# A change to a kernel

A Trainium2 kernel in raw Bass. Each change is traced through the code before it is run; then its result is given, and at the end why.

## The inputs

From the reference program:

~~~python
D_MODEL = 2048
BATCH = 1
SEQ = 512
DEPTH = 1
DEC_BATCH = 8
DEC_SEQ = 1
PAST_LEN = 512
PAGE_SIZE = 128
ATTN_HEADS = 8
ATTN_HEAD_DIM = 128
IDX_HEADS = 16
IDX_HEAD_DIM = 64
TOPK_MAX = 256
Q_BLOCK = 128
RET_HEADS = 8
RET_DK = 128
RET_DV = 128
RET_CHUNK = 128
ROPE_BASE = 10000.0
D_FF = 4 * D_MODEL
EPS = 1e-6
MIX_WIDTH = ATTN_HEADS * ATTN_HEAD_DIM + RET_HEADS * RET_DV
PROJ_SPLITS = (ATTN_HEADS * ATTN_HEAD_DIM, ATTN_HEAD_DIM, ATTN_HEAD_DIM,
               IDX_HEADS * IDX_HEAD_DIM, IDX_HEAD_DIM, IDX_HEADS,
               RET_HEADS * RET_DK, RET_HEADS * RET_DK, RET_HEADS * RET_DV, RET_HEADS * RET_DV)
PROJ_WIDTH = sum(PROJ_SPLITS)
kernel_name = 'dsa_retention_parallel_hybrid_step'
_drawn_inputs = setup_inputs
def setup_inputs(seed: int = 0) -> dict:
    key = jax.random.key(seed)
    ks = jax.random.split(key, 17)
    n_pages = PAST_LEN // PAGE_SIZE
    used = DEC_BATCH * n_pages
    n_pool = used + max(1, used // 4)
    f32 = jnp.float32
    gamma = 1.0 - jnp.exp2(-5.0 - jnp.arange(RET_HEADS, dtype=f32))
    ret_std = jnp.sqrt(1.0 / (1.0 - gamma ** 2)) * (RET_DK ** -0.5)
    page_table = jax.random.permutation(ks[6], n_pool)[:used].reshape(DEC_BATCH, n_pages).astype(jnp.int32)
    return {
        'x_prompt': jax.random.normal(ks[0], (BATCH, SEQ, D_MODEL), f32),
        'x_sample': jax.random.normal(ks[1], (DEC_BATCH, DEC_SEQ, D_MODEL), f32),
        'cache_k': jax.random.normal(ks[2], (n_pool, PAGE_SIZE, ATTN_HEAD_DIM), f32),
        'cache_v': jax.random.normal(ks[3], (n_pool, PAGE_SIZE, ATTN_HEAD_DIM), f32),
        'cache_idx_k': jax.random.normal(ks[4], (n_pool, PAGE_SIZE, IDX_HEAD_DIM), f32),
        'state_ret': jax.random.normal(ks[5], (DEC_BATCH, RET_HEADS, RET_DK, RET_DV), f32) * ret_std[None, :, None, None],
        'page_table': page_table,
        'norm1_g': 1.0 + 0.02 * jax.random.normal(ks[7], (D_MODEL,), f32),
        'w_in': jax.random.normal(ks[8], (D_MODEL, PROJ_WIDTH), f32) * (D_MODEL ** -0.5),
        'idx_k_norm_g': 1.0 + 0.02 * jax.random.normal(ks[9], (IDX_HEAD_DIM,), f32),
        'idx_k_norm_b': 0.02 * jax.random.normal(ks[10], (IDX_HEAD_DIM,), f32),
        'w_out': jax.random.normal(ks[11], (MIX_WIDTH, D_MODEL), f32) * (MIX_WIDTH ** -0.5),
        'norm2_g': 1.0 + 0.02 * jax.random.normal(ks[12], (D_MODEL,), f32),
        'w_up': jax.random.normal(ks[13], (D_MODEL, D_FF), f32) * (D_MODEL ** -0.5),
        'w_down': jax.random.normal(ks[14], (D_FF, D_MODEL), f32) * (D_FF ** -0.5),
        'final_norm_g': 1.0 + 0.02 * jax.random.normal(ks[15], (D_MODEL,), f32),
    }
def setup_inputs(seed=0):
    import zlib
    import numpy as np
    out = dict(_drawn_inputs(seed))
    spreads = {}
    factors = {'norm2_g': 3.364, 'final_norm_g': 2.733}
    for name, (base, spread) in spreads.items():
        noise = np.random.default_rng([zlib.crc32(name.encode()), seed]).standard_normal(out[name].shape)
        drawn = base * np.exp(spread * noise) if base else spread * noise
        out[name] = __import__('jax').numpy.asarray(drawn.astype(out[name].dtype))
    for name, factor in factors.items():
        out[name] = (out[name] * factor).astype(out[name].dtype)
    return out
~~~

## The kernel

This version passes the check below. Parts that the changes do not touch are left out, as marked.

~~~python
from contextlib import ExitStack, contextmanager
import concourse.bass as bass
from concourse import mybir
P = 128
D = 2048
KT = D // P
NP_, NS = 512, 8
T = NP_ + NS
HT = T // 2
QB = NP_ // P
NH = 8
IH, ID = 16, 64
TOPK = 128
PAGES = 4
CL = PAGES * P
CW = CL + 2
DFF = 4 * D
CH = 8
NCHUNK = DFF // (CH * P)
EPS = 1e-6
MASKED = -1e30
TAKEN = -3.0e38
OFF_QA, OFF_KA, OFF_VA, OFF_QI = 0, 1024, 1152, 1280
OFF_KI, OFF_QR, OFF_KR, OFF_VR, OFF_GR = 2304, 2384, 3408, 4432, 5456
KIWI = ID + IH
RING = 4
TILE_QI, TILE_QA, TILE_HEAD, TILE_OUT, TILE_MLP = 3, 11, 19, 51, 67
TAKEN0 = 2
UNITS = 2 * TILE_MLP + NCHUNK * (2 * CH + KT)
F32, F32R, BF16, I32 = mybir.dt.float32, mybir.dt.float32r, mybir.dt.bfloat16, mybir.dt.int32
ALU = mybir.AluOpType
ACT = mybir.ActivationFunctionType
X = mybir.AxisListType.X
def unit_of(tile):
    return 2 * tile
class Chain:
    def __init__(self, eng, sem):
        self.eng, self.sem, self.n, self.at = eng, sem, 0, 0
    def __call__(self, ins):
        ins.then_inc(self.sem, 1)
        self.n += 1
        self.eng.wait_ge(self.sem, self.at + self.n)
    @contextmanager
    def loop(self, count, per):
        at, n = self.at, self.n
        with self.eng.Fori(0, count) as i:
            self.at, self.n = at + i * per, n
            yield i
            assert self.n - n == per, f"{self.n - n} steps in a round, not {per}"
        self.at, self.n = at, n + count * per
def build(nc, x_prompt, x_sample, cache_k, cache_v, cache_idx_k, state_ret, page_table, norm1_g, w_in,
# ... lines 52 to 54 left out
    with ctx:
        BASE = 16512
        def at(name, offset, shape, dt=F32):
            return nc.alloc_sbuf_tensor_at(name, shape, dt, offset=BASE + offset)
        def sem(name):
            return ctx.enter_context(nc.semaphore(name))
        a_hi = at("a_hi", 0, [P, KT, T], F32R)
        a_lo = at("a_lo", 33280, [P, KT, T], F32R)
        w_raw = at("w_raw", 66560, [P, 2, 8, P])
        w_hi = at("w_hi", 74752, [P, RING, 8, P], F32R)
        w_lo = at("w_lo", 91136, [P, RING, 8, P], F32R)
        M0 = 107520
        mix = at("mix", M0, [P, KT, T])
# ... lines 68 to 73 left out
        xr = at("xr", R0, [P, KT, T])
# ... lines 75 to 85 left out
        rq = at("rq", R0, [P, T])
        rk = at("rk", R0 + 2080, [P, T])
        rv = at("rv", R0 + 4160, [P, T])
        rg = at("rg", R0 + 6240, [P, T])
        dh = at("dh", R0 + 8320, [P, NP_])
        ro = at("ro", R0 + 10368, [P, T])
        rs = at("rs", R0 + 12448, [P, NS, P])
# ... lines 93 to 101 left out
        const, ones, gcol, rb, kt, vtok, vs, kit, wi, am, st, pt_i = small.values()
# ... lines 103 to 124 left out
        sd_h = at("sd_h", H0, [P, 1280])
        pt_h = at("pt_h", H0 + 5120, [P, 1280])
        vbd = at("vbd", H0 + 5120, [NS, NS, P])
        ktok = at("ktok", H0 + 10240, [P, QB, P])
        rst = at("rst", H0 + 10240, [P, P])
        ks_tok = at("ks_tok", H0 + 12288, [NS, P])
        vtok_r = at("vtok_r", H0 + 12800, [P, QB, P])
        vs_tok = at("vs_tok", H0 + 14848, [NS, P])
        qc = at("qc", H0 + 15360, [P, NP_])
        t2 = at("t2", H0 + 17408, [P, T])
# ... lines 135 to 147 left out
        G = ctx.enter_context(nc.psum_tensor("product", [P, 4, 512], F32))
        B = ctx.enter_context(nc.psum_tensor("banks", [P, 4, 512], F32))
        def pair(p, rows=P):
            return G[0:rows, 2 * p:2 * p + 2, 0:HT]
        def halves(x):
            return x.rearrange("p (a b) -> p a b", a=2)
        def one(i):
            return bass.ds(i, 1)
        def row(x, i):
            return x[:, one(i), :].rearrange("p o n -> p (o n)")
        QOFF = [0, 128, 384, 768]
        KOFF = [0, 512, 896, 1152]
        xt_dram = nc.dram_tensor("x_transposed", (P, KT * T), F32).ap()
        s_raw = [sem(f"weights_loaded_{u}") for u in range(2)]
        s_hi, s_lo, s_used = sem("weights_hi"), sem("weights_lo"), sem("weights_used")
        s_evac = sem("tile_taken")
# ... lines 164 to 183 left out
                "head_exp", "head_p", "decay_loaded", "state_loaded", "prompt_state_stored",
                "sample_state_stored", "ret_v", "values_diagonal", "ret_squared", "gate_tanh",
                "ret_sqrt", "head_done"))
        (s_t1h, s_t1, s_xb, s_n2, s_n2m, s_n2v, s_n2s, s_rb2, s_t2h, s_t2, s_b, s_nf, s_nfm, s_nfv, s_nfs, s_yt,
         s_yx, s_ye, s_out, s_chain) = (
            sem(n) for n in (
                "mixed_hi", "mixed_lo", "x_back", "sum2", "sum2_spread", "var2", "sqrt2", "rms2_ready", "h2_hi",
                "h2_lo", "hidden_ready", "sumf", "sumf_spread", "varf", "sqrtf", "y_scaled", "y_turned",
                "y_taken", "y_stored", "vector_step"))
        block = ctx.enter_context(nc.Block())
        @block.sync
        def _(sp):
            def load_unit(slot, n, src, cols=P):
                if not isinstance(n, int) or n >= 2:
                    sp.wait_ge(s_lo, n - 1)
                sp.dma_start(w_raw[:, slot, :, 0:cols], src.rearrange("(k p) c -> p k c", p=P)).then_inc(s_raw[slot], 16)
            def rows(w, half, col, cols=P):
                return w[half * 1024:half * 1024 + 1024, bass.ds(col, cols)]
            sp.dma_start(pt_i[:, :], page_table.rearrange("b j -> (b j)")[None, :]).then_inc(s_pt, 16)
# ... lines 203 to 227 left out
                    load_unit(u % 2, unit_of(TILE_QA) + 4 * i + u, rows(w_in, u % 2, OFF_QA + 256 * i + P * (u // 2)))
            with sp.Fori(0, NH) as i:
                for u in range(8):
                    off = (OFF_QR, OFF_KR, OFF_VR, OFF_GR)[u // 2]
                    load_unit(u % 2, unit_of(TILE_HEAD) + 8 * i + u, rows(w_in, u % 2, off + P * i))
                    if u == 2:
                        sp.wait_ge(s_head, i + 1)
                        sp.dma_start(dh[:, :], decay[one(i), :, :].rearrange("a p n -> (a p) n")).then_inc(s_dh, 16)
                        sp.wait_ge(s_rso, 16 * i + 16)
                        sp.dma_start(rs[:, :, :], state_ret[:, one(i), :, :].rearrange("b a d e -> d (b a) e")
                                     ).then_inc(s_rs, 16)
                sp.wait_ge(s_xd, 24 * i + TAKEN0 + 19)
                sp.dma_start(rs_p[0, one(i), :, :].rearrange("a d e -> (a d) e"), rst[:, :]).then_inc(s_rst, 16)
                sp.wait_ge(s_xd, 24 * i + TAKEN0 + 21)
                sp.dma_start(rs_s[:, one(i), :, :].rearrange("b a d e -> d (b a) e"), rs[:, :, :]).then_inc(s_rso, 16)
            with sp.Fori(0, KT // 2) as i:
                for u in range(4):
                    load_unit(u % 2, unit_of(TILE_OUT) + 4 * i + u, rows(w_out, u % 2, 256 * i + P * (u // 2)))
# ... lines 246 to 254 left out
            sp.wait_ge(s_kvo, 64)
            sp.wait_ge(s_rst, 16 * NH + 16)
            sp.wait_ge(s_rso, 16 * NH + 16)
            sp.wait_ge(s_out, 16 * 5)
        @block.gpsimd
        def _(pool):
            def low(n, slot, raw, cols=P):
                pool.wait_ge(s_hi, n + 1)
                pool.wait_ge(s_raw[raw], 16 * (n // 2 + 1) if isinstance(n, int) else 0)
                nc.gpsimd.tensor_tensor(w_lo[:, slot, :, 0:cols], w_raw[:, raw, :, 0:cols],
                                        w_hi[:, slot, :, 0:cols].bitcast(F32), ALU.subtract).then_inc(s_lo, 1)
            for n in range(6):
                low(n, n % RING, n % 2, KIWI if n >= 4 else P)
            with pool.Fori(0, (UNITS - 6) // RING) as i:
                for u in range(RING):
                    n = 6 + 4 * i + u
                    slot, raw = (6 + u) % RING, u % 2
                    pool.wait_ge(s_hi, n + 1)
                    pool.wait_ge(s_raw[raw], 16 * (2 * i + 3 + u // 2 + 1))
                    nc.gpsimd.tensor_tensor(w_lo[:, slot, :, :], w_raw[:, raw, :, :],
                                            w_hi[:, slot, :, :].bitcast(F32), ALU.subtract).then_inc(s_lo, 1)
        @block.tensor
        def _(pe):
            def unit(n, slot, hi, lo, out, first, last, k0=0, cols=P, ready=None, ready_at=0):
                pe.wait_ge(s_lo, n + 1)
                for k in range(8):
                    if ready is not None:
                        pe.wait_ge(ready, ready_at + k0 + k + 1)
                    for part, (w, a) in enumerate(((w_hi, hi), (w_hi, lo), (w_lo, hi))):
                        for half in range(2):
                            last_mm = nc.tensor.matmul(
                                out[:, half, :], w[:, slot, k, 0:cols], a[:, k0 + k, half * HT:(half + 1) * HT],
                                start=(first and k == 0 and part == 0), stop=(last and k == 7 and part == 2))
                return last_mm
            def tile(m, m_static, n, base_unit, cols=P, ready=None, between=None):
                out = pair(m_static % 2)[0:cols]
                if m_static >= 2:
                    pe.wait_ge(s_evac, m - 1)
                a = unit(n, base_unit % RING, a_hi, a_lo, out, True, False, 0, cols, ready)
                a.then_inc(s_used, 1)
                if between:
                    between()
                b = unit(n + 1, (base_unit + 1) % RING, a_hi, a_lo, out, False, True, 8, cols, ready)
                b.then_inc(s_used, 1)
            def turn(out, x, n):
                return nc.tensor.transpose(out, x, ident[0:n, 0:n])
            def mm(out, lhsT, rhs, start=True, stop=True):
                return nc.tensor.matmul(out, lhsT, rhs, start=start, stop=stop, skip_group_check=True)
# ... lines 303 to 417 left out
            last.then_inc(s_so, 1)
            pe.wait_ge(s_head, 1)
            with pe.Fori(0, NH) as i:
                m0, n0 = TILE_HEAD + 4 * i, unit_of(TILE_HEAD) + 8 * i
                e0 = 24 * i
                def head_tile(u, between=None):
                    tile(m0 + u, TILE_HEAD + u, n0 + 2 * u, unit_of(TILE_HEAD) + 2 * u, between=between)
                def fill(e):
                    pe.wait_ge(s_xd, e0 + TAKEN0 + max(e - 3, 0))
                    return e % 4
                head_tile(0)
                pe.wait_ge(s_qc, i + 1)
                for b in range(QB):
                    x = fill(b)
                    mm(B[:, x, 0:P * (b + 1)], qc[:, b * P:(b + 1) * P], kt[:, 0:P * (b + 1)]).then_inc(s_xp, 1)
                head_tile(1)
                pe.wait_ge(s_pn, i + 1)
                for k in range(QB):
                    x = fill(4 + k)
                    for b in range(k, QB):
                        last = turn(B[:, x, (b - k) * P:(b - k + 1) * P],
                                    p_h[:, QOFF[b] + k * P:QOFF[b] + (k + 1) * P], P)
                    last.then_inc(s_xp, 1)
                pe.wait_ge(s_rk, i + 1)
                for k in range(QB):
                    x = fill(8 + k)
                    mm(B[:, x, 0:NP_ - k * P], rk[:, k * P:(k + 1) * P], rq[:, k * P:NP_]).then_inc(s_xp, 1)
                x = fill(12)
                for k in range(QB):
                    last = mm(B[:, x, k * P:NP_], vtok[:, k, :], pt_h[:, KOFF[k]:KOFF[k] + NP_ - k * P],
                              start=(k == 0), stop=(k == QB - 1))
                last.then_inc(s_xp, 1)
                x = fill(13)
                for k in range(QB):
                    last = turn(B[:, x, k * P:(k + 1) * P], rk[:, k * P:(k + 1) * P], P)
                last.then_inc(s_xp, 1)
                turn(B[0:NS, fill(14), 0:P], rk[:, NP_:T], P).then_inc(s_xp, 1)
                head_tile(2)
                pe.wait_ge(s_evac, m0 + 3)
                x = fill(15)
                for k in range(QB):
                    last = turn(B[:, x, k * P:(k + 1) * P], rv[:, k * P:(k + 1) * P], P)
                last.then_inc(s_xp, 1)
                turn(B[0:NS, fill(16), 0:P], rv[:, NP_:T], P).then_inc(s_xp, 1)
                x = fill(17)
                pe.wait_ge(s_xd, e0 + TAKEN0 + 16)
                for k in range(QB):
                    last = mm(B[:, x, k * P:NP_], vtok_r[:, k, :], sd_h[:, KOFF[k]:KOFF[k] + NP_ - k * P],
                              start=(k == 0), stop=(k == QB - 1))
                last.then_inc(s_xp, 1)
                x = fill(18)
                for k in range(QB):
                    last = mm(B[:, x, 0:P], ktok[:, k, :], vtok_r[:, k, :], start=(k == 0), stop=(k == QB - 1))
                last.then_inc(s_xp, 1)
                pe.wait_ge(s_vbd, i + 1)
                for j in range(2):
                    x = fill(19 + j)
                    mm(B[:, x, :], ks_tok[:, :], vbd[:, 4 * j:4 * j + 4, :]).then_inc(s_xp, 1)
                def sample_output():
                    x = fill(21)
                    pe.wait_ge(s_xd, e0 + TAKEN0 + 21)
                    for b in range(NS):
                        last = mm(B[:, x, b:b + 1], rs[:, b, :], rq[:, NP_ + b:NP_ + b + 1])
                    last.then_inc(s_xp, 1)
                head_tile(3, between=sample_output)
                pe.wait_ge(s_sq, 2 * i + 2)
                for half in range(2):
                    mm(B[:, fill(22 + half), 0:HT], ones[:, :], rv[:, half * HT:(half + 1) * HT]).then_inc(s_xp, 1)
            with pe.Fori(0, KT // 2) as i:
                for u in range(2):
                    tile(TILE_OUT + 2 * i + u, TILE_OUT + u, unit_of(TILE_OUT) + 4 * i + 2 * u,
                         unit_of(TILE_OUT) + 2 * u, ready=s_t1)
            pe.wait_ge(s_n2, KT + 1)
            for half in range(2):
                last = mm(B[:, half, 0:HT], ones[:, :], ssum[:, half * HT:(half + 1) * HT])
            last.then_inc(s_n2m, 1)
            with pe.Fori(0, NCHUNK) as c:
                m0, n0 = TILE_MLP + 24 * c, unit_of(TILE_MLP) + 32 * c
# ... lines 496 to 521 left out
        def _(act):
            def high(n, slot, raw, cols=P, first=False):
                act.wait_ge(s_raw[raw], 16 * (n // 2 + 1) if isinstance(n, int) else n)
                if not first:
                    act.wait_ge(s_used, n - 3)
                nc.scalar.copy(w_hi[:, slot, :, 0:cols], w_raw[:, raw, :, 0:cols]).then_inc(s_hi, 1)
            def high_at(base, four_i, u):
                act.wait_ge(s_raw[u % 2], 8 * four_i + 16 * ((base + u) // 2 + 1))
                act.wait_ge(s_used, four_i + base + u - 3)
                nc.scalar.copy(w_hi[:, (base + u) % RING, :, :], w_raw[:, u % 2, :, :]).then_inc(s_hi, 1)
            def act_fn(out, in_, fn, **kw):
                return nc.scalar.activation(out, in_, fn, **kw)
# ... lines 534 to 598 left out
            for b in range(NS):
# ... lines 600 to 602 left out
                nc.scalar.copy(kt_b[:, b % 2, 0:CL], B[:, b % 2, :])
                nc.scalar.copy(kt_b[:, b % 2, CL:CL + 1], kt[:, NP_ + b:NP_ + b + 1]).then_inc(s_ak, 1)
            act.wait_ge(s_nms, 1)
            act_fn(p_s[:, :], p_s[:, :], ACT.Exp, bias=st[0:64, 42:43], accum_out=st[0:64, 43:44]).then_inc(s_exps, 1)
            with act.Fori(0, NH) as i:
                base, i8 = unit_of(TILE_HEAD) + 2, 8 * i
                def swap(m, done):
                    act.wait_ge(s_used, 2 * m + 2)
                    p = m_pair
                    nc.scalar.copy(t2[0:64, :].rearrange("p (a b) -> p a b", a=2), G[64:128, 2 * p:2 * p + 2, 0:HT])
                    nc.scalar.copy(t2[64:128, :].rearrange("p (a b) -> p a b", a=2), G[0:64, 2 * p:2 * p + 2, 0:HT]
                                   ).then_inc(s_swap, 1)
                high_at(base, i8, 0)
                high_at(base, i8, 1)
                act.wait_ge(s_head, i + 1)
                m_pair = TILE_HEAD % 2
                swap(TILE_HEAD + 4 * i, 0)
                for b in range(QB):
                    act.wait_ge(s_nm, 4 * i + b + 1)
                    n = slice(QOFF[b], QOFF[b] + P * (b + 1))
                    act_fn(p_h[:, n], p_h[:, n], ACT.Exp, bias=st[:, 25 + b:26 + b],
                           accum_out=st[:, 29 + b:30 + b]).then_inc(s_exp, 1)
                high_at(base, i8, 2)
                high_at(base, i8, 3)
                act.wait_ge(s_rq, i + 1)
                m_pair = (TILE_HEAD + 1) % 2
                swap(TILE_HEAD + 1 + 4 * i, 1)
                high_at(base, i8, 4)
                high_at(base, i8, 5)
                act.wait_ge(s_xd, 24 * i + TAKEN0 + 18)
                act_fn(rv[:, 0:NP_], ro[:, 0:NP_], ACT.Square).then_inc(s_sq, 1)
                high_at(base, i8, 6)
                high_at(base, i8, 7)
                act.wait_ge(s_xd, 24 * i + TAKEN0 + 22)
                act_fn(rv[:, NP_:T], ro[:, NP_:T], ACT.Square).then_inc(s_sq, 1)
                act.wait_ge(s_evac, TILE_HEAD + 4 * i + 4)
                act_fn(t2[:, :], rg[:, :], ACT.Tanh, scale=0.5).then_inc(s_th, 1)
                act.wait_ge(s_xd, 24 * i + TAKEN0 + 24)
                act_fn(rk[:, :], rv[:, :], ACT.Sqrt).then_inc(s_hs, 1)
            act.wait_ge(s_head, NH + 1)
            act.dma_start(xr[:, :, :].rearrange("p k t -> p (k t)"), xt_dram).then_inc(s_xb, 16)
            act.wait_ge(s_used, unit_of(TILE_OUT))
            for k in range(KT):
                nc.scalar.copy(a_hi[:, k, :], mix[:, k, :]).then_inc(s_t1h, 1)
            with act.Fori(0, KT // 2) as i:
                for u in range(4):
                    high_at(unit_of(TILE_OUT) + 2, 4 * i, u)
            act.wait_ge(s_evac, TILE_MLP)
            for k in range(KT):
                act_fn(a_hi[:, k, :], xr[:, k, :], ACT.Identity, scale=g2[:, k:k + 1]).then_inc(s_t2h, 1)
            act.wait_ge(s_n2v, 1)
            act_fn(ny[:, :], nv[:, :], ACT.Sqrt).then_inc(s_n2s, 1)
            first = unit_of(TILE_MLP) + 2
            with act.Fori(0, (UNITS - first) // 4) as i:
                for u in range(4):
                    high_at(first, 4 * i, u)
            for u in range((UNITS - first) % 4):
                high_at(first, (UNITS - first) // 4 * 4, u)
            act.wait_ge(s_nfv, 1)
            act_fn(ny[:, :], nv[:, :], ACT.Sqrt).then_inc(s_nfs, 1)
            for q in range(4):
                act.wait_ge(s_yx, 4 * q + 4)
# ... lines 665 to 672 left out
        def _(dve):
            v = nc.vector
            step = Chain(dve, s_chain)
            def newton(y, var, t):
                step(v.reciprocal(y, y))
                step(v.tensor_tensor(t, var, y, ALU.mult))
                step(v.tensor_tensor(t, t, y, ALU.mult))
                step(v.tensor_scalar(t, t, -0.5, 1.5, ALU.mult, ALU.add))
                step(v.tensor_tensor(y, y, t, ALU.mult))
# ... lines 682 to 706 left out
            def scaled(out, m, p, rows_=P):
                dve.wait_ge(s_used, 2 * m + 2)
                v.tensor_tensor(out, pair(p, rows_), halves(rb[0:rows_, :]), ALU.mult).then_inc(s_evac, 1)
# ... lines 710 to 729 left out
            def spread(x):
                return x.unsqueeze(2).to_broadcast([P, 5, ID])
            def per_column(x):
                return x.unsqueeze(1).to_broadcast([P, 5, ID])
# ... lines 734 to 803 left out
                def take(scores, n_rows):
                    for _ in range(TOPK // 8 // 4):
                        m8 = st[0:n_rows, 48:56]
                        step(v.max(m8, scores))
                        v.tensor_copy(st[:, 65:66], st[:, 64:65])
                        step(v.match_replace(scores, m8, scores, TAKEN))
                        v.tensor_copy(st[:, 65:66], st[:, 64:65])
# ... lines 811 to 839 left out
            with step.loop(NH, 12) as i:
                m0, e0 = TILE_HEAD + 4 * i, 24 * i
                def full(e):
                    dve.wait_ge(s_xp, e0 + e + 1)
                    return e % 4
                def rotate(out, m, p, s_out, nth, c):
                    dve.wait_ge(s_used, 2 * m + 2)
                    dve.wait_ge(s_swap, 2 * i + nth)
                    v.scalar_tensor_tensor(out=halves(out), in0=pair(p), scalar=c, in1=halves(cs[:, 0, :]),
                                           op0=ALU.mult, op1=ALU.mult)
                    v.scalar_tensor_tensor(out=t2[:, :], in0=t2[:, :], scalar=c, in1=cs[:, 1, :],
                                           op0=ALU.mult, op1=ALU.mult).then_inc(s_evac, 1)
                    dve.wait_ge(s_evac, m + 1)
                    v.tensor_tensor(out, out, t2[:, :], ALU.add).then_inc(s_out, 1)
                v.tensor_copy(st[:, 37:41], zeta[:, :, one(i)].rearrange("p k o -> p (k o)"))
                step(v.tensor_copy(st[:, 41:42], gamma[:, one(i)]))
                v.tensor_copy(qc[:, :], row(qa, i)[:, 0:NP_]).then_inc(s_qc, 1)
                rotate(rq[:, :], m0, TILE_HEAD % 2, s_rq, 1, 1.0)
                for b in range(QB):
                    n = slice(QOFF[b], QOFF[b] + P * (b + 1))
                    x = full(b)
                    v.scalar_tensor_tensor(out=p_h[:, n], in0=B[:, x, 0:P * (b + 1)], scalar=scale,
                                           in1=cmask if b == 0 else am[:, b - 1, 0:P * (b + 1)],
                                           op0=ALU.mult, op1=ALU.add).then_inc(s_xd, 1)
                    dve.wait_ge(s_xd, e0 + TAKEN0 + b + 1)
                    v.tensor_reduce(st[:, 25 + b:26 + b], p_h[:, n], X, ALU.max, negate=True).then_inc(s_nm, 1)
                for b in range(QB):
                    n = slice(QOFF[b], QOFF[b] + P * (b + 1))
                    dve.wait_ge(s_exp, 4 * i + b + 1)
                    step(v.reciprocal(st[:, 33 + b:34 + b], st[:, 29 + b:30 + b]))
                    last = v.tensor_scalar(p_h[:, n], p_h[:, n], st[:, 33 + b:34 + b], None, ALU.mult)
                last.then_inc(s_pn, 1)
                rotate(rk[:, :], m0 + 1, (TILE_HEAD + 1) % 2, s_rk, 2, P ** -0.5)
                for k in range(QB):
                    n = NP_ - k * P
                    v.tensor_copy(pt_h[:, KOFF[k]:KOFF[k] + n], B[:, full(4 + k), 0:n]).then_inc(s_xd, 1)
                dve.wait_ge(s_dh, 16 * i + 16)
                for k in range(QB):
                    n = NP_ - k * P
                    v.tensor_tensor(sd_h[:, KOFF[k]:KOFF[k] + n], B[:, full(8 + k), 0:n], dh[:, 0:n], ALU.mult
                                    ).then_inc(s_xd, 1)
                v.tensor_copy(row(mix, i)[:, 0:NP_], B[:, full(12), :]).then_inc(s_xd, 1)
                dve.wait_ge(s_rst, 16 * i + 16)
                v.tensor_tensor(ktok[:, :, :], B[:, full(13), :].rearrange("p (k d) -> p k d", d=P),
                                st[:, 37:41].unsqueeze(2).to_broadcast([P, QB, P]), ALU.mult).then_inc(s_xd, 1)
                v.tensor_copy(ks_tok[:, :], B[0:NS, full(14), 0:P]).then_inc(s_xd, 1)
                scaled(halves(rv[:, :]), m0 + 2, TILE_HEAD % 2)
                v.tensor_copy(vtok_r[:, :, :], B[:, full(15), :].rearrange("p (k d) -> p k d", d=P)).then_inc(s_xd, 1)
                v.tensor_copy(vs_tok[:, :], B[0:NS, full(16), 0:P]).then_inc(s_xd, 1)
                dve.wait_ge(s_xd, e0 + TAKEN0 + 17)
                v.tensor_tensor(vbd[:, :, :], vs_tok[:, :].unsqueeze(1).to_broadcast([NS, NS, P]),
                                ident[0:NS, 0:NS].unsqueeze(2).to_broadcast([NS, NS, P]), ALU.mult).then_inc(s_vbd, 1)
                v.tensor_copy(ro[:, 0:NP_], B[:, full(17), :]).then_inc(s_xd, 1)
                v.tensor_copy(rst[:, :], B[:, full(18), 0:P]).then_inc(s_xd, 1)
                dve.wait_ge(s_rs, 16 * i + 16)
                for j in range(2):
                    r4 = rs[:, 4 * j:4 * j + 4, :]
                    v.scalar_tensor_tensor(out=r4, in0=r4, scalar=st[:, 41:42],
                                           in1=B[:, full(19 + j), :].rearrange("p (b e) -> p b e", e=P),
                                           op0=ALU.mult, op1=ALU.add).then_inc(s_xd, 1)
                v.tensor_copy(ro[:, NP_:T], B[:, full(21), 0:NS]).then_inc(s_xd, 1)
                dve.wait_ge(s_used, 2 * (m0 + 3) + 2)
                v.tensor_tensor(halves(rg[:, :]), pair((TILE_HEAD + 1) % 2), halves(rb[:, :]), ALU.mult
                                ).then_inc(s_evac, 1)
                dve.wait_ge(s_evac, m0 + 4)
                for half in range(2):
                    v.tensor_scalar(rv[:, half * HT:(half + 1) * HT], B[:, full(22 + half), 0:HT], 1.0 / P, EPS,
                                    ALU.mult, ALU.add).then_inc(s_xd, 1)
                dve.wait_ge(s_th, i + 1)
                step(v.scalar_tensor_tensor(out=rg[:, :], in0=t2[:, :], scalar=1.0, in1=rg[:, :],
                                            op0=ALU.add, op1=ALU.mult))
                dve.wait_ge(s_hs, i + 1)
                newton(rk[:, :], rv[:, :], rq[:, :])
                step(v.tensor_tensor(rk[:, :], rk[:, :], ro[:, :], ALU.mult))
                v.scalar_tensor_tensor(out=row(mix, i + NH), in0=rk[:, :], scalar=0.5, in1=rg[:, :],
                                       op0=ALU.mult, op1=ALU.mult).then_inc(s_head, 1)
            for k in range(KT):
                dve.wait_ge(s_t1h, k + 1)
                v.tensor_tensor(a_lo[:, k, :], mix[:, k, :], a_hi[:, k, :].bitcast(F32), ALU.subtract
                                ).then_inc(s_t1, 1)
            v.memset(ssum[:, :], 0.0).then_inc(s_n2, 1)
            dve.wait_ge(s_xb, 16)
            with step.loop(KT // 2, 2) as i:
                for u in range(2):
                    t = 2 * i + u
                    m = TILE_OUT + t
                    dve.wait_ge(s_used, 2 * m + 2)
                    xt = row(xr, t)
                    v.tensor_tensor(halves(xt), pair((TILE_OUT + u) % 2), halves(xt), ALU.add).then_inc(s_evac, 1)
# ... lines 929 to 932 left out
            def inverse_rms(s_m, s_v, s_s, between=None):
                dve.wait_ge(s_m, 1)
                v.tensor_scalar(halves(nv[:, :]), B[:, 0:2, 0:HT], 1.0 / D, EPS, ALU.mult, ALU.add).then_inc(s_v, 1)
                if between:
                    between()
                dve.wait_ge(s_s, 1)
                newton(ny[:, :], nv[:, :], u1[:, :])
                step(v.tensor_copy(rb[:, :], ny[:, :]))
            def split_h2():
                for k in range(KT):
                    dve.wait_ge(s_t2h, k + 1)
                    v.scalar_tensor_tensor(out=a_lo[:, k, :], in0=xr[:, k, :], scalar=g2[:, k:k + 1],
                                           in1=a_hi[:, k, :].bitcast(F32), op0=ALU.mult, op1=ALU.subtract
                                           ).then_inc(s_t2, 1)
# ... lines 947 to 982 left out
_INS = ['x_prompt', 'x_sample', 'cache_k', 'cache_v', 'cache_idx_k', 'state_ret', 'page_table', 'norm1_g', 'w_in',
        'idx_k_norm_g', 'idx_k_norm_b', 'w_out', 'norm2_g', 'w_up', 'w_down', 'final_norm_g']
_OUTS = [(1, 512, 2048), (8, 1, 2048), (1, 512, 128), (1, 512, 128), (1, 512, 64), (1, 8, 128, 128),
# ... lines 986 to 1006 left out
def kernel(**inputs):
# ... lines 1008 to 1017 left out
    for name, a in arrays.items():
        args.append(nc.dram_tensor(name, a.shape, _mybir.dt.from_np(a.dtype), kind="ExternalInput").ap())
    for i, shape in enumerate(_OUTS):
        args.append(nc.dram_tensor(f"out_{i}_dram", shape, _mybir.dt.float32, kind="ExternalOutput").ap())
# ... lines 1022 to 1025 left out
~~~

## The check

Each version is built for the chip and then run in the instruction-level simulator with its race detector on. The run must end, and the outputs must be finite and agree with the reference within bounds. A version can fail by a data race, a semaphore race, a deadlock, NaN or inf, wrong values, a read of memory that it has not written, or a refusal by the build. The simulator fills memory that was never written with NaN and refuses most reads of bytes that still belong to an earlier tile.

## Change 1, to the kernel above

~~~diff
--- before.py
+++ after.py
@@ -184,10 +184,10 @@
                 "head_exp", "head_p", "decay_loaded", "state_loaded", "prompt_state_stored",
                 "sample_state_stored", "ret_v", "values_diagonal", "ret_squared", "gate_tanh",
                 "ret_sqrt", "head_done"))
-        (s_t1h, s_t1, s_xb, s_n2, s_n2m, s_n2v, s_n2s, s_rb2, s_t2h, s_t2, s_b, s_nf, s_nfm, s_nfv, s_nfs, s_yt,
+        (s_t1h, s_t1p, s_t1, s_xb, s_n2, s_n2m, s_n2v, s_n2s, s_rb2, s_t2h, s_t2, s_b, s_nf, s_nfm, s_nfv, s_nfs, s_yt,
          s_yx, s_ye, s_out, s_chain) = (
             sem(n) for n in (
-                "mixed_hi", "mixed_lo", "x_back", "sum2", "sum2_spread", "var2", "sqrt2", "rms2_ready", "h2_hi",
+                "mixed_hi", "mixed_lo_pool", "mixed_lo", "x_back", "sum2", "sum2_spread", "var2", "sqrt2", "rms2_ready", "h2_hi",
                 "h2_lo", "hidden_ready", "sumf", "sumf_spread", "varf", "sqrtf", "y_scaled", "y_turned",
                 "y_taken", "y_stored", "vector_step"))
         block = ctx.enter_context(nc.Block())
@@ -228,18 +228,14 @@
                     load_unit(u % 2, unit_of(TILE_QA) + 4 * i + u, rows(w_in, u % 2, OFF_QA + 256 * i + P * (u // 2)))
             with sp.Fori(0, NH) as i:
                 for u in range(8):
-                    off = (OFF_QR, OFF_KR, OFF_VR, OFF_GR)[u // 2]
+                    off = (OFF_VR, OFF_QR, OFF_KR, OFF_GR)[u // 2]
                     load_unit(u % 2, unit_of(TILE_HEAD) + 8 * i + u, rows(w_in, u % 2, off + P * i))
-                    if u == 2:
+                    if u == 4:
                         sp.wait_ge(s_head, i + 1)
                         sp.dma_start(dh[:, :], decay[one(i), :, :].rearrange("a p n -> (a p) n")).then_inc(s_dh, 16)
                         sp.wait_ge(s_rso, 16 * i + 16)
                         sp.dma_start(rs[:, :, :], state_ret[:, one(i), :, :].rearrange("b a d e -> d (b a) e")
                                      ).then_inc(s_rs, 16)
-                sp.wait_ge(s_xd, 24 * i + TAKEN0 + 19)
-                sp.dma_start(rs_p[0, one(i), :, :].rearrange("a d e -> (a d) e"), rst[:, :]).then_inc(s_rst, 16)
-                sp.wait_ge(s_xd, 24 * i + TAKEN0 + 21)
-                sp.dma_start(rs_s[:, one(i), :, :].rearrange("b a d e -> d (b a) e"), rs[:, :, :]).then_inc(s_rso, 16)
             with sp.Fori(0, KT // 2) as i:
                 for u in range(4):
                     load_unit(u % 2, unit_of(TILE_OUT) + 4 * i + u, rows(w_out, u % 2, 256 * i + P * (u // 2)))
@@ -265,21 +261,30 @@
                                         w_hi[:, slot, :, 0:cols].bitcast(F32), ALU.subtract).then_inc(s_lo, 1)
             for n in range(6):
                 low(n, n % RING, n % 2, KIWI if n >= 4 else P)
-            with pool.Fori(0, (UNITS - 6) // RING) as i:
-                for u in range(RING):
-                    n = 6 + 4 * i + u
-                    slot, raw = (6 + u) % RING, u % 2
-                    pool.wait_ge(s_hi, n + 1)
-                    pool.wait_ge(s_raw[raw], 16 * (2 * i + 3 + u // 2 + 1))
-                    nc.gpsimd.tensor_tensor(w_lo[:, slot, :, :], w_raw[:, raw, :, :],
-                                            w_hi[:, slot, :, :].bitcast(F32), ALU.subtract).then_inc(s_lo, 1)
+            def low_units(first, last):
+                with pool.Fori(0, (last - first) // RING) as i:
+                    for u in range(RING):
+                        slot, raw = (first + u) % RING, u % 2
+                        pool.wait_ge(s_hi, first + 4 * i + u + 1)
+                        pool.wait_ge(s_raw[raw], 16 * (2 * i + (first + u) // 2 + 1))
+                        nc.gpsimd.tensor_tensor(w_lo[:, slot, :, :], w_raw[:, raw, :, :],
+                                                w_hi[:, slot, :, :].bitcast(F32), ALU.subtract).then_inc(s_lo, 1)
+            low_units(6, unit_of(TILE_OUT) + 4)
+            for k in range(NH):
+                pool.wait_ge(s_t1h, k + 1)
+                nc.gpsimd.tensor_tensor(a_lo[:, k, :], mix[:, k, :], a_hi[:, k, :].bitcast(F32), ALU.subtract
+                                        ).then_inc(s_t1p, 1)
+            low_units(unit_of(TILE_OUT) + 4, UNITS)
         @block.tensor
         def _(pe):
             def unit(n, slot, hi, lo, out, first, last, k0=0, cols=P, ready=None, ready_at=0):
                 pe.wait_ge(s_lo, n + 1)
                 for k in range(8):
                     if ready is not None:
-                        pe.wait_ge(ready, ready_at + k0 + k + 1)
+                        if ready is s_t1:
+                            pe.wait_ge(*((s_t1p, k0 + k + 1) if k0 + k < NH else (s_t1, k0 + k + 1 - NH)))
+                        else:
+                            pe.wait_ge(ready, ready_at + k0 + k + 1)
                     for part, (w, a) in enumerate(((w_hi, hi), (w_hi, lo), (w_lo, hi))):
                         for half in range(2):
                             last_mm = nc.tensor.matmul(
@@ -425,64 +430,66 @@
                 def fill(e):
                     pe.wait_ge(s_xd, e0 + TAKEN0 + max(e - 3, 0))
                     return e % 4
+                def values_and_scores():
+                    pe.wait_ge(s_evac, m0 + 1)
+                    x = fill(0)
+                    for k in range(QB):
+                        last = turn(B[:, x, k * P:(k + 1) * P], rv[:, k * P:(k + 1) * P], P)
+                    last.then_inc(s_xp, 1)
+                    turn(B[0:NS, fill(1), 0:P], rv[:, NP_:T], P).then_inc(s_xp, 1)
+                    pe.wait_ge(s_qc, i + 1)
+                    for b in range(QB):
+                        mm(B[:, fill(2 + b), 0:P * (b + 1)], qc[:, b * P:(b + 1) * P], kt[:, 0:P * (b + 1)]
+                           ).then_inc(s_xp, 1)
+                def output_and_decay():
+                    x = fill(10)
+                    pe.wait_ge(s_xd, e0 + TAKEN0 + 10)
+                    for k in range(QB):
+                        last = mm(B[:, x, k * P:NP_], vtok[:, k, :], pt_h[:, KOFF[k]:KOFF[k] + NP_ - k * P],
+                                  start=(k == 0), stop=(k == QB - 1))
+                    last.then_inc(s_xp, 1)
+                    pe.wait_ge(s_rk, i + 1)
+                    for k in range(QB):
+                        mm(B[:, fill(11 + k), 0:NP_ - k * P], rk[:, k * P:(k + 1) * P], rq[:, k * P:NP_]
+                           ).then_inc(s_xp, 1)
+                    x = fill(15)
+                    for k in range(QB):
+                        last = turn(B[:, x, k * P:(k + 1) * P], rk[:, k * P:(k + 1) * P], P)
+                    last.then_inc(s_xp, 1)
+                    turn(B[0:NS, fill(16), 0:P], rk[:, NP_:T], P).then_inc(s_xp, 1)
                 head_tile(0)
-                pe.wait_ge(s_qc, i + 1)
-                for b in range(QB):
-                    x = fill(b)
-                    mm(B[:, x, 0:P * (b + 1)], qc[:, b * P:(b + 1) * P], kt[:, 0:P * (b + 1)]).then_inc(s_xp, 1)
-                head_tile(1)
+                head_tile(1, between=values_and_scores)
+                head_tile(2)
                 pe.wait_ge(s_pn, i + 1)
                 for k in range(QB):
-                    x = fill(4 + k)
+                    x = fill(6 + k)
                     for b in range(k, QB):
                         last = turn(B[:, x, (b - k) * P:(b - k + 1) * P],
                                     p_h[:, QOFF[b] + k * P:QOFF[b] + (k + 1) * P], P)
                     last.then_inc(s_xp, 1)
-                pe.wait_ge(s_rk, i + 1)
-                for k in range(QB):
-                    x = fill(8 + k)
-                    mm(B[:, x, 0:NP_ - k * P], rk[:, k * P:(k + 1) * P], rq[:, k * P:NP_]).then_inc(s_xp, 1)
-                x = fill(12)
-                for k in range(QB):
-                    last = mm(B[:, x, k * P:NP_], vtok[:, k, :], pt_h[:, KOFF[k]:KOFF[k] + NP_ - k * P],
-                              start=(k == 0), stop=(k == QB - 1))
-                last.then_inc(s_xp, 1)
-                x = fill(13)
-                for k in range(QB):
-                    last = turn(B[:, x, k * P:(k + 1) * P], rk[:, k * P:(k + 1) * P], P)
-                last.then_inc(s_xp, 1)
-                turn(B[0:NS, fill(14), 0:P], rk[:, NP_:T], P).then_inc(s_xp, 1)
-                head_tile(2)
-                pe.wait_ge(s_evac, m0 + 3)
-                x = fill(15)
-                for k in range(QB):
-                    last = turn(B[:, x, k * P:(k + 1) * P], rv[:, k * P:(k + 1) * P], P)
-                last.then_inc(s_xp, 1)
-                turn(B[0:NS, fill(16), 0:P], rv[:, NP_:T], P).then_inc(s_xp, 1)
-                x = fill(17)
-                pe.wait_ge(s_xd, e0 + TAKEN0 + 16)
+                head_tile(3, between=output_and_decay)
+                pe.wait_ge(s_vbd, i + 1)
+                for j in range(2):
+                    x = fill(17 + j)
+                    pe.wait_ge(s_xd, e0 + TAKEN0 + 17)
+                    mm(B[:, x, :], ks_tok[:, :], vbd[:, 4 * j:4 * j + 4, :]).then_inc(s_xp, 1)
+                x = fill(19)
                 for k in range(QB):
                     last = mm(B[:, x, k * P:NP_], vtok_r[:, k, :], sd_h[:, KOFF[k]:KOFF[k] + NP_ - k * P],
                               start=(k == 0), stop=(k == QB - 1))
                 last.then_inc(s_xp, 1)
-                x = fill(18)
+                x = fill(20)
                 for k in range(QB):
                     last = mm(B[:, x, 0:P], ktok[:, k, :], vtok_r[:, k, :], start=(k == 0), stop=(k == QB - 1))
                 last.then_inc(s_xp, 1)
-                pe.wait_ge(s_vbd, i + 1)
-                for j in range(2):
-                    x = fill(19 + j)
-                    mm(B[:, x, :], ks_tok[:, :], vbd[:, 4 * j:4 * j + 4, :]).then_inc(s_xp, 1)
-                def sample_output():
-                    x = fill(21)
-                    pe.wait_ge(s_xd, e0 + TAKEN0 + 21)
-                    for b in range(NS):
-                        last = mm(B[:, x, b:b + 1], rs[:, b, :], rq[:, NP_ + b:NP_ + b + 1])
-                    last.then_inc(s_xp, 1)
-                head_tile(3, between=sample_output)
-                pe.wait_ge(s_sq, 2 * i + 2)
-                for half in range(2):
-                    mm(B[:, fill(22 + half), 0:HT], ones[:, :], rv[:, half * HT:(half + 1) * HT]).then_inc(s_xp, 1)
+                x = fill(21)
+                pe.wait_ge(s_xd, e0 + TAKEN0 + 19)
+                for b in range(NS):
+                    last = mm(B[:, x, b:b + 1], rs[:, b, :], rq[:, NP_ + b:NP_ + b + 1])
+                last.then_inc(s_xp, 1)
+                for n, cols in enumerate((slice(0, NP_), slice(NP_, T))):
+                    pe.wait_ge(s_sq, 2 * i + 1 + n)
+                    mm(B[:, fill(22 + n), 0:cols.stop - cols.start], ones[:, :], rv[:, cols]).then_inc(s_xp, 1)
             with pe.Fori(0, KT // 2) as i:
                 for u in range(2):
                     tile(TILE_OUT + 2 * i + u, TILE_OUT + u, unit_of(TILE_OUT) + 4 * i + 2 * u,
@@ -604,8 +611,10 @@
                 nc.scalar.copy(kt_b[:, b % 2, CL:CL + 1], kt[:, NP_ + b:NP_ + b + 1]).then_inc(s_ak, 1)
             act.wait_ge(s_nms, 1)
             act_fn(p_s[:, :], p_s[:, :], ACT.Exp, bias=st[0:64, 42:43], accum_out=st[0:64, 43:44]).then_inc(s_exps, 1)
+            for u in range(2):
+                high_at(unit_of(TILE_HEAD) + 2, 0, u)
             with act.Fori(0, NH) as i:
-                base, i8 = unit_of(TILE_HEAD) + 2, 8 * i
+                base, i8 = unit_of(TILE_HEAD) + 4, 8 * i
                 def swap(m, done):
                     act.wait_ge(s_used, 2 * m + 2)
                     p = m_pair
@@ -614,9 +623,6 @@
                                    ).then_inc(s_swap, 1)
                 high_at(base, i8, 0)
                 high_at(base, i8, 1)
-                act.wait_ge(s_head, i + 1)
-                m_pair = TILE_HEAD % 2
-                swap(TILE_HEAD + 4 * i, 0)
                 for b in range(QB):
                     act.wait_ge(s_nm, 4 * i + b + 1)
                     n = slice(QOFF[b], QOFF[b] + P * (b + 1))
@@ -624,40 +630,43 @@
                            accum_out=st[:, 29 + b:30 + b]).then_inc(s_exp, 1)
                 high_at(base, i8, 2)
                 high_at(base, i8, 3)
-                act.wait_ge(s_rq, i + 1)
                 m_pair = (TILE_HEAD + 1) % 2
-                swap(TILE_HEAD + 1 + 4 * i, 1)
+                swap(TILE_HEAD + 1 + 4 * i, 0)
                 high_at(base, i8, 4)
                 high_at(base, i8, 5)
-                act.wait_ge(s_xd, 24 * i + TAKEN0 + 18)
-                act_fn(rv[:, 0:NP_], ro[:, 0:NP_], ACT.Square).then_inc(s_sq, 1)
+                act.wait_ge(s_rq, i + 1)
+                m_pair = (TILE_HEAD + 2) % 2
+                swap(TILE_HEAD + 2 + 4 * i, 1)
                 high_at(base, i8, 6)
                 high_at(base, i8, 7)
+                act.wait_ge(s_evac, TILE_HEAD + 4 * i + 4)
+                act_fn(t2[:, :], rg[:, :], ACT.Tanh, scale=0.5).then_inc(s_th, 1)
+                act.wait_ge(s_xd, 24 * i + TAKEN0 + 20)
+                act_fn(rv[:, 0:NP_], ro[:, 0:NP_], ACT.Square).then_inc(s_sq, 1)
                 act.wait_ge(s_xd, 24 * i + TAKEN0 + 22)
                 act_fn(rv[:, NP_:T], ro[:, NP_:T], ACT.Square).then_inc(s_sq, 1)
-                act.wait_ge(s_evac, TILE_HEAD + 4 * i + 4)
-                act_fn(t2[:, :], rg[:, :], ACT.Tanh, scale=0.5).then_inc(s_th, 1)
+                act.dma_start(rs_p[0, one(i), :, :].rearrange("a d e -> (a d) e"), rst[:, :]).then_inc(s_rst, 16)
+                act.dma_start(rs_s[:, one(i), :, :].rearrange("b a d e -> d (b a) e"), rs[:, :, :]).then_inc(s_rso, 16)
                 act.wait_ge(s_xd, 24 * i + TAKEN0 + 24)
                 act_fn(rk[:, :], rv[:, :], ACT.Sqrt).then_inc(s_hs, 1)
-            act.wait_ge(s_head, NH + 1)
-            act.dma_start(xr[:, :, :].rearrange("p k t -> p (k t)"), xt_dram).then_inc(s_xb, 16)
             act.wait_ge(s_used, unit_of(TILE_OUT))
             for k in range(KT):
+                if k == KT - 1:
+                    act.wait_ge(s_head, NH + 1)
                 nc.scalar.copy(a_hi[:, k, :], mix[:, k, :]).then_inc(s_t1h, 1)
+            act.dma_start(xr[:, :, :].rearrange("p k t -> p (k t)"), xt_dram).then_inc(s_xb, 16)
             with act.Fori(0, KT // 2) as i:
                 for u in range(4):
-                    high_at(unit_of(TILE_OUT) + 2, 4 * i, u)
+                    high_at(unit_of(TILE_OUT) + 4, 4 * i, u)
             act.wait_ge(s_evac, TILE_MLP)
             for k in range(KT):
                 act_fn(a_hi[:, k, :], xr[:, k, :], ACT.Identity, scale=g2[:, k:k + 1]).then_inc(s_t2h, 1)
             act.wait_ge(s_n2v, 1)
             act_fn(ny[:, :], nv[:, :], ACT.Sqrt).then_inc(s_n2s, 1)
-            first = unit_of(TILE_MLP) + 2
+            first = unit_of(TILE_MLP) + 4
             with act.Fori(0, (UNITS - first) // 4) as i:
                 for u in range(4):
                     high_at(first, 4 * i, u)
-            for u in range((UNITS - first) % 4):
-                high_at(first, (UNITS - first) // 4 * 4, u)
             act.wait_ge(s_nfv, 1)
             act_fn(ny[:, :], nv[:, :], ACT.Sqrt).then_inc(s_nfs, 1)
             for q in range(4):
@@ -854,14 +863,16 @@
                 v.tensor_copy(st[:, 37:41], zeta[:, :, one(i)].rearrange("p k o -> p (k o)"))
                 step(v.tensor_copy(st[:, 41:42], gamma[:, one(i)]))
                 v.tensor_copy(qc[:, :], row(qa, i)[:, 0:NP_]).then_inc(s_qc, 1)
-                rotate(rq[:, :], m0, TILE_HEAD % 2, s_rq, 1, 1.0)
+                scaled(halves(rv[:, :]), m0, TILE_HEAD % 2)
+                v.tensor_copy(vtok_r[:, :, :], B[:, full(0), :].rearrange("p (k d) -> p k d", d=P)).then_inc(s_xd, 1)
+                v.tensor_copy(vs_tok[:, :], B[0:NS, full(1), 0:P]).then_inc(s_xd, 1)
                 for b in range(QB):
                     n = slice(QOFF[b], QOFF[b] + P * (b + 1))
-                    x = full(b)
+                    x = full(2 + b)
                     v.scalar_tensor_tensor(out=p_h[:, n], in0=B[:, x, 0:P * (b + 1)], scalar=scale,
                                            in1=cmask if b == 0 else am[:, b - 1, 0:P * (b + 1)],
                                            op0=ALU.mult, op1=ALU.add).then_inc(s_xd, 1)
-                    dve.wait_ge(s_xd, e0 + TAKEN0 + b + 1)
+                    dve.wait_ge(s_xd, e0 + TAKEN0 + b + 3)
                     v.tensor_reduce(st[:, 25 + b:26 + b], p_h[:, n], X, ALU.max, negate=True).then_inc(s_nm, 1)
                 for b in range(QB):
                     n = slice(QOFF[b], QOFF[b] + P * (b + 1))
@@ -869,41 +880,35 @@
                     step(v.reciprocal(st[:, 33 + b:34 + b], st[:, 29 + b:30 + b]))
                     last = v.tensor_scalar(p_h[:, n], p_h[:, n], st[:, 33 + b:34 + b], None, ALU.mult)
                 last.then_inc(s_pn, 1)
-                rotate(rk[:, :], m0 + 1, (TILE_HEAD + 1) % 2, s_rk, 2, P ** -0.5)
+                rotate(rq[:, :], m0 + 1, (TILE_HEAD + 1) % 2, s_rq, 1, 1.0)
                 for k in range(QB):
                     n = NP_ - k * P
-                    v.tensor_copy(pt_h[:, KOFF[k]:KOFF[k] + n], B[:, full(4 + k), 0:n]).then_inc(s_xd, 1)
+                    v.tensor_copy(pt_h[:, KOFF[k]:KOFF[k] + n], B[:, full(6 + k), 0:n]).then_inc(s_xd, 1)
+                rotate(rk[:, :], m0 + 2, TILE_HEAD % 2, s_rk, 2, P ** -0.5)
+                v.tensor_copy(row(mix, i)[:, 0:NP_], B[:, full(10), :]).then_inc(s_xd, 1)
                 dve.wait_ge(s_dh, 16 * i + 16)
                 for k in range(QB):
                     n = NP_ - k * P
-                    v.tensor_tensor(sd_h[:, KOFF[k]:KOFF[k] + n], B[:, full(8 + k), 0:n], dh[:, 0:n], ALU.mult
+                    v.tensor_tensor(sd_h[:, KOFF[k]:KOFF[k] + n], B[:, full(11 + k), 0:n], dh[:, 0:n], ALU.mult
                                     ).then_inc(s_xd, 1)
-                v.tensor_copy(row(mix, i)[:, 0:NP_], B[:, full(12), :]).then_inc(s_xd, 1)
                 dve.wait_ge(s_rst, 16 * i + 16)
-                v.tensor_tensor(ktok[:, :, :], B[:, full(13), :].rearrange("p (k d) -> p k d", d=P),
+                v.tensor_tensor(ktok[:, :, :], B[:, full(15), :].rearrange("p (k d) -> p k d", d=P),
                                 st[:, 37:41].unsqueeze(2).to_broadcast([P, QB, P]), ALU.mult).then_inc(s_xd, 1)
-                v.tensor_copy(ks_tok[:, :], B[0:NS, full(14), 0:P]).then_inc(s_xd, 1)
-                scaled(halves(rv[:, :]), m0 + 2, TILE_HEAD % 2)
-                v.tensor_copy(vtok_r[:, :, :], B[:, full(15), :].rearrange("p (k d) -> p k d", d=P)).then_inc(s_xd, 1)
-                v.tensor_copy(vs_tok[:, :], B[0:NS, full(16), 0:P]).then_inc(s_xd, 1)
-                dve.wait_ge(s_xd, e0 + TAKEN0 + 17)
+                v.tensor_copy(ks_tok[:, :], B[0:NS, full(16), 0:P]).then_inc(s_xd, 1)
                 v.tensor_tensor(vbd[:, :, :], vs_tok[:, :].unsqueeze(1).to_broadcast([NS, NS, P]),
                                 ident[0:NS, 0:NS].unsqueeze(2).to_broadcast([NS, NS, P]), ALU.mult).then_inc(s_vbd, 1)
-                v.tensor_copy(ro[:, 0:NP_], B[:, full(17), :]).then_inc(s_xd, 1)
-                v.tensor_copy(rst[:, :], B[:, full(18), 0:P]).then_inc(s_xd, 1)
+                scaled(halves(rg[:, :]), m0 + 3, (TILE_HEAD + 1) % 2)
                 dve.wait_ge(s_rs, 16 * i + 16)
                 for j in range(2):
                     r4 = rs[:, 4 * j:4 * j + 4, :]
                     v.scalar_tensor_tensor(out=r4, in0=r4, scalar=st[:, 41:42],
-                                           in1=B[:, full(19 + j), :].rearrange("p (b e) -> p b e", e=P),
+                                           in1=B[:, full(17 + j), :].rearrange("p (b e) -> p b e", e=P),
                                            op0=ALU.mult, op1=ALU.add).then_inc(s_xd, 1)
+                v.tensor_copy(ro[:, 0:NP_], B[:, full(19), :]).then_inc(s_xd, 1)
+                v.tensor_copy(rst[:, :], B[:, full(20), 0:P]).then_inc(s_xd, 1)
                 v.tensor_copy(ro[:, NP_:T], B[:, full(21), 0:NS]).then_inc(s_xd, 1)
-                dve.wait_ge(s_used, 2 * (m0 + 3) + 2)
-                v.tensor_tensor(halves(rg[:, :]), pair((TILE_HEAD + 1) % 2), halves(rb[:, :]), ALU.mult
-                                ).then_inc(s_evac, 1)
-                dve.wait_ge(s_evac, m0 + 4)
-                for half in range(2):
-                    v.tensor_scalar(rv[:, half * HT:(half + 1) * HT], B[:, full(22 + half), 0:HT], 1.0 / P, EPS,
+                for n, cols in enumerate((slice(0, NP_), slice(NP_, T))):
+                    v.tensor_scalar(rv[:, cols], B[:, full(22 + n), 0:cols.stop - cols.start], 1.0 / P, EPS,
                                     ALU.mult, ALU.add).then_inc(s_xd, 1)
                 dve.wait_ge(s_th, i + 1)
                 step(v.scalar_tensor_tensor(out=rg[:, :], in0=t2[:, :], scalar=1.0, in1=rg[:, :],
@@ -913,7 +918,7 @@
                 step(v.tensor_tensor(rk[:, :], rk[:, :], ro[:, :], ALU.mult))
                 v.scalar_tensor_tensor(out=row(mix, i + NH), in0=rk[:, :], scalar=0.5, in1=rg[:, :],
                                        op0=ALU.mult, op1=ALU.mult).then_inc(s_head, 1)
-            for k in range(KT):
+            for k in range(NH, KT):
                 dve.wait_ge(s_t1h, k + 1)
                 v.tensor_tensor(a_lo[:, k, :], mix[:, k, :], a_hi[:, k, :].bitcast(F32), ALU.subtract
                                 ).then_inc(s_t1, 1)
~~~

### Trace

1. The diff in order.
 - Semaphores: adds `s_t1p`, and the name tuple gains one entry at the same place.
 - SP: head weights become V, Q, K, G; the `dh`/`rs` loads move from `u == 2` to `u == 4`; the `rst`/`rs` stores leave SP.
 - Pool: the loop becomes `low_units`, with the subtraction for `a_lo` rows 0..7 in the middle.
 - PE: `unit` picks `s_t1p` or `s_t1`; the head body is renumbered over elements 0..23 of `B`.
 - ACT: units 40 and 41 are rounded before the loop; bases grow by 2; the head-start `s_head` wait goes; Tanh, Square and stores move; the `xr` load follows the mix copies.
 - DVE: new element order; rms split 512+8; `a_lo` only for rows 8..15.

2. Do the `s_xd` numbers still count 24? DVE increments, in order: 0 `vtok_r`, 1 `vs_tok`, 2-5 `p_h`, 6-9 `pt_h`, 10 `mix`, 11-14 `sd_h`, 15 `ktok`, 16 `ks_tok`, 17-18 `rs`, 19 `ro`, 20 `rst`, 21 `ro` sample, 22-23 `rv`. That is 24, and PE issues `s_xp` in the same order. `fill(e)` waits for e-3 taken, so element e-4, the last user of bank e%4, is out. At e=0..3 the wait is e0+2, all of the previous head.

3. Does each PE read follow its writer?
 - Element 10 waits +10: `pt_h` 6-9 done.
 - 17 and 18 wait +17 and `s_vbd`: `ks_tok` and `vbd` done.
 - 19 waits through fill +16: `vtok_r` and `sd_h` done.
 - 20 has +17: `ktok` done.
 - 21 waits +19: both `rs` halves done.
 - 22 and 23 wait `s_sq` 2i+1 and 2i+2.
 Every producer is covered.

4. Chain count: `step.loop(NH, 12)`. Gamma 1, reciprocals 4, `rg` 1, newton 5, `rk` 1: 12. The assertion holds.

5. Product pairs: TILE_HEAD = 19. Tiles m0..m0+3 use pairs 1, 0, 1, 0. DVE takes `rv` from 1, `rq` from 0, `rk` from 1, `rg` from 0. ACT's `m_pair` is 20%2=0, then 21%2=1. `s_swap` is 2i+1 for m0+1 and 2i+2 for m0+2, matching `rotate`. PE's `s_evac >= m-1` protects each pair, since `rotate` increments it after both its own read and ACT's.

6. Removed `act.wait_ge(s_head, i + 1)` guarded `t2` against the earlier head's read in the `rg` step. The first swap now follows `s_nm` 4i+4 on ACT. DVE raises that in head i, after the previous head's `rg` step was waited on by Chain. Closed. The second swap keeps `s_rq`. Tanh waits `s_evac` m0+4, raised after `rk`'s add on the strict-FIFO VectorE queue.

7. Removed `dve.wait_ge(s_xd, e0 + TAKEN0 + 17)` before `vbd`: `vs_tok` is element 1, and DVE has waited for count e0+2+6 in the score loop. `vbd` shares H0+5120 with `pt_h`; it is written after `full(16)`, when PE's element 10 is finished. Removed `s_evac` m0+4 before `rg`: `s_th` implies it, because ACT waited for it before Tanh.

8. `rst` shares H0+10240 with `ktok`. `rst` is written after `full(20)`, PE's last read of `ktok`. The next `ktok` waits `s_rst` 16i+16, raised by ACT's store. That store follows +22, so `rst` (20) and `rs` (17, 18) are complete. SP's next `rs` load waits `s_rso`, and `s_head` puts it behind element 21. `vtok_r` ends at H0+14848 where `vs_tok` begins; no new overlap among printed buffers. The place of `p_h` is left out.

9. `rv` now starts the head. Its earlier readers are ACT Sqrt (`s_hs` was waited), newton (Chain) and PE (`full(23)`). Square overwrites columns 0..511 at +20, long after the transposes 0 and 1. DVE's rms write to 0..511 and ACT's Square of 512..519 touch different bytes; 512 fp32 columns fill exactly one bank.

10. Weight ring, head 0. ACT rounds 40 and 41 early: `s_used >= 37, 38`, units 36 and 37 of tile 18. In the loop 42, 43 need used 39, 40 (tile 19 done). 44, 45 need 41, 42: tile 20, whose `between` needs only DVE elements 0-1 and `s_qc`. 46, 47 need 43, 44 (tile 21). The second swap needs the same tile. 48 needs 45, before tile 22's `between`; 49 needs 46, after it, and that `between` needs `s_rk`, whose swap is already issued. No cycle.

11. SP: the head i wait on `s_head` i+1 sits after loading unit 42+8i. The previous head's ACT needs up to 41+8i, loaded at u=0..3. Unit 43+8i is wanted only in head i. So the move to `u == 4` covers the longer lead; SP no longer waits to issue the stores. Head 7's lead units 102..105 come from the output loop's first round.

12. Pool: UNITS = 134+8*32 = 390. Ranges 6..105 give 25 rounds, 106..389 give 71. Raw count for unit 106: 16*(53+1), right for slot 0. Before the mix rows Pool needs highs through 105, which ACT makes in head 7. ACT then copies mix without needing more lows. ACT's 106..137 is 8 rounds; 138..389 is 252 = 4*63, so the dropped remainder is empty.

13. `s_t1p`: PE unit k0=0 waits 1..8 on Pool, unit k0=8 waits `s_t1` 1..8 from DVE's rows 8..15. `a_lo` overwrite: ACT waited `s_used` 102 before `s_t1h`, so PE has finished with it. The Pool operands are all SBUF, in the types `w_lo` uses.

14. Mix rows 0..14 are copied before `s_head` 9. Row 14 is written by head 6; ACT has seen head 7's final `s_xd`, later on DVE. Row 15 has the wait.

15. Does the `xr` load hit head 7's `rs` store? With the printed names `xr` covers R0+12448, and no `s_rso` wait precedes the load. Previously SP issued the store and the load on ACT's queue came right behind the `s_head` wait; now it follows sixteen more copies and `s_head`, on the store's own queue. The Trainium skill says same-queue DMAs are not ordered as to completion, though within one queue of one SDMA engine a later descriptor's completion implies the earlier finished reading; so the order here rests on that, and is not sealed by a semaphore. The value of R0 at each line is partly hidden.

16. Tanh before Square: DVE waits `s_th` only after element 23, so no cycle. PE el 22 needs the first Square, which needs +20, which needs no later PE element.

17. Weighing: counts, banks, ring and semaphores all close. The riskiest new access is the `t2` swap without `s_head`, closed by `act.wait_ge(s_nm, 4 * i + b + 1)`. The leftover doubts are the `xr`/`rs` pair and hidden placements. The forecast is a pass.

Verdict before the run: it passes the check (chance of passing: 83 in 100).

### Result

The version passed the check.

## Why change 1 passed

A near version deadlocked:

~~~text
DeadlockException: Deadlock detected!
simulate(): machine quiescent with 6 timeline(s) still parked — deadlock:
  Core 0: SP waits for DVE, DVE waits for PE, PE waits for ACT, ACT waits for SP.
  The program has branches, so an instruction said to be still to come may never run.
  Core 0: SP is stuck at I-5529 (FusedRegOps, just before kernel.py:235): head_done (Sem180) is 1 and must be >= 2. DVE I-5088 (TensorScalarPtr, kernel.py:919) would add 1, but comes 20 instructions after I-5043, where DVE is stuck.
[cut]
~~~

From that version to this one:

~~~diff
--- before.py
+++ after.py
@@ -231,5 +231,5 @@
                     off = (OFF_VR, OFF_QR, OFF_KR, OFF_GR)[u // 2]
                     load_unit(u % 2, unit_of(TILE_HEAD) + 8 * i + u, rows(w_in, u % 2, off + P * i))
-                    if u == 2:
+                    if u == 4:
                         sp.wait_ge(s_head, i + 1)
                         sp.dma_start(dh[:, :], decay[one(i), :, :].rearrange("a p n -> (a p) n")).then_inc(s_dh, 16)
~~~

The change rounds head weights four units ahead of use, two more than before. With `base, i8 = unit_of(TILE_HEAD) + 4, 8 * i`, ACT in head i rounds units 42+8i to 49+8i. The last four, 46+8i to 49+8i, belong to SP's next round, at u = 0 to 3. SP must therefore load all four before it waits for that head's end in `sp.wait_ge(s_head, i + 1)`. The line `if u == 4:` puts that wait after them.

With `u == 2` SP stops after unit 40+8i. In its round i = 1 it has loaded unit 48 but not 49, and waits for `s_head` >= 2. The message reports just that: `head_done` is 1 and must be >= 2. ACT likely stands at `high_at(base, i8, 7)` of head 0, waiting for the raw load of unit 49. Tanh and both Squares come after it, so PE likely waits on `s_sq` and DVE on `full(22)`; I-5088, which would raise `s_head`, comes 20 instructions after the stuck I-5043. That matches the cycle SP, DVE, PE, ACT, SP. The old kernel, with base `unit_of(TILE_HEAD) + 2`, needed only 38+8i and 39+8i ahead, both loaded before `u == 2`. The rule comes from the code; the message confirms it.

The trace in hindsight. The forecast was right. Step 11 decided it: the previous head's ACT "needs up to 41+8i, loaded at u=0..3", and the `u == 4` wait follows those loads. Step 17 named the `t2` swap as riskiest; the near version shows that the load order was.

Step 10 is false where tile 20's `between` "needs only DVE elements 0-1 and `s_qc`": it also has `pe.wait_ge(s_evac, m0 + 1)`. DVE's `scaled` meets that before element 0, so no cycle follows. The other counts hold when recomputed.

Step 15's doubt remains in the passing version: no `s_rso` wait stands between the last `rs` store and the `xr` load. The pass settles nothing about that on a chip. Steps 8 and 15 rest partly on left-out placements.

To carry over. When a change makes a consumer fetch further ahead across a loop boundary, recount which of the loader's next-round loads the current round needs, and check that the loader issues all of them before its wait for the current round's end.
